# A change to a kernel

A Trainium2 kernel in Tile. Each change is traced through the code before it is run; then its result is given, and at the end why.

## The inputs

From the reference program:

~~~python
D_MODEL = 1024
BATCH = 1
SEQ = 256
DEPTH = 1
DEC_BATCH = 1
DEC_SEQ = 2048
PAST_LEN = 128
GLA_HEADS = 4
GLA_WIDTH = D_MODEL // 2
GLA_DV = GLA_WIDTH // GLA_HEADS
GLA_DK = GLA_DV // 2
GLA_KWIDTH = GLA_HEADS * GLA_DK
GLA_GATE_RANK = 16
GLA_GATE_TAU = 16.0
GLA_CHUNK = 64
SGU_HEADS = 4
SGU_WIDTH = D_MODEL // 4
SGU_HEAD_DIM = SGU_WIDTH // SGU_HEADS
SGU_CHUNK = 128
POOL_WINDOWS = (2, 4, 8, 16)
POOL_GROUPS = len(POOL_WINDOWS)
POOL_WIDTH = D_MODEL // 4
POOL_GROUP_DIM = POOL_WIDTH // POOL_GROUPS
MIX_WIDTH = GLA_WIDTH + SGU_WIDTH + POOL_WIDTH
D_FF = ((8 * D_MODEL // 3 + 127) // 128) * 128
EPS = 1e-6
IN_PARTS = (GLA_KWIDTH, GLA_KWIDTH, GLA_WIDTH, GLA_WIDTH, 2 * GLA_GATE_RANK,
            SGU_WIDTH, SGU_WIDTH, POOL_WIDTH)
IN_WIDTH = sum(IN_PARTS)
IN_SPLITS = tuple(int(s) for s in np.cumsum(IN_PARTS)[:-1])
kernel_name = "hybrid_gla_sgu_pool_encoder"
_first_inputs = setup_inputs
_narrow_inputs = setup_inputs
~~~

The reference program's inputs, by name, type and shape:

~~~text
x_prompt: float32 [1, 256, 1024]
x_sample: float32 [1, 2048, 1024]
norm1_g: float32 [1, 1024]
w_in: float32 [1, 1024, 2336]
gla_gate_w2: float32 [1, 2, 16, 256]
gla_gate_b: float32 [1, 2, 256]
gla_norm_g: float32 [1, 512]
sgu_ln_g: float32 [1, 256]
sgu_ln_b: float32 [1, 256]
sgu_w: float32 [1, 4, 128, 128]
sgu_b: float32 [1, 4, 128]
pool_w: float32 [1, 4, 64, 64]
pool_scale: float32 [1, 256]
w_o: float32 [1, 1024, 1024]
norm2_g: float32 [1, 1024]
w_ffn_in: float32 [1, 1024, 5632]
conv_w: float32 [1, 3, 2816]
conv_b: float32 [1, 2816]
w_ffn_out: float32 [1, 2816, 1024]
norm_f: float32 [1024]
~~~

## The kernel

This version passes the check below. Parts that the changes do not touch are left out, as marked.

~~~python
import heapq
from contextlib import ExitStack
import numpy as np
import concourse.bass as bass
import concourse.tile as tile
from concourse import mybir
from concourse._compat import with_exitstack
F32 = mybir.dt.float32
F32R = mybir.dt.float32r
U8 = mybir.dt.uint8
AF = mybir.ActivationFunctionType
ALU = mybir.AluOpType
PSUM = bass.MemoryType.PSUM
DRAM = bass.MemoryType.DRAM
P = 128
D = 1024
KD = D // P
S_SAMPLE = 2048
S_PROMPT = 256
T = S_SAMPLE + S_PROMPT
NT = T // P
DFF = 2816
NJ = DFF // P
EPS = 1e-6
W1C = 1312
W2C = 1024
NRAW = 4
NAO = 10
NSR = 3
NT1 = 6
NRG = 3
NX = 4
AB = dict(acc=2, sq=1, hh=2, rb=1)
HG = 4
FG = (8, 3, 6, 16, 5, 2)
FF = (3, 2, 4, 3, 1, 0)
GD0 = (2, 2, 2, 5, 2, 2)
GF0 = (1, 1, 1, 2, 1, 1)
GD1 = (2, 2, 2, 2, 2, 2)
GF1 = (1, 1, 1, 2, 1, 1)
HP = (5, 3, 3, 3)
HL = (2, 2)
BM = (12, 9, 1, 6, 3)
MAN = ("DVE", "Activation", "Pool", "SP")
G1 = (0, 512, 896, 1312)
PARTS = (4, 3, 3, 4, 4, 4)
NU = max(PARTS)
CW = 292
C_ID = 0
C_TF = 128
C_TB = 256
C_MF = 384
C_MB = 512
C_CI = 640
C_IW = 642
C_EL = 644
C_ER = 660
C_N = 676
V_G1 = 0
V_SO = 8
V_G2 = 16
V_NF = 24
V_SB = 32
V_CW = 36
V_CB = V_CW + 3 * NJ
V_N = V_CB + NJ
CH = 288
BLOCKS = [
# ... lines 69 to 72 left out
SUPERS = [(12, 4), (8, 4), (16, 2), (4, 4), (0, 4)]
class Pipe:
    def __init__(self):
        self.pos, self.n, self.heap = 0, 0, []
    def add(self, gen, delay=0):
        self.n += 1
        heapq.heappush(self.heap, (self.pos + delay, self.n, gen))
    def step(self):
        at, n, gen = heapq.heappop(self.heap)
        try:
            d = next(gen)
        except StopIteration:
            return
        heapq.heappush(self.heap, (max(at, self.pos) + d, n, gen))
    def tick(self):
        self.pos += 1
        while self.heap and self.heap[0][0] <= self.pos:
            self.step()
    def flush(self):
        while self.heap:
            self.step()
@with_exitstack
def trunk(ctx: ExitStack, tc: tile.TileContext, xT, wa, wb, gw2, gb, rows, wsT, plw, wo, w1, w2, vec, cst, yT):
    nc = tc.nc
    V, SC, GP, TE, SY = nc.vector, nc.scalar, nc.gpsimd, nc.tensor, nc.sync
    const = ctx.enter_context(tc.tile_pool(name="const", bufs=1))
    rawp = ctx.enter_context(tc.tile_pool(name="rawp", bufs=NRAW, side="right"))
    psp = ctx.enter_context(tc.tile_pool(name="psp", bufs=1, space=PSUM))
    dr = ctx.enter_context(tc.tile_pool(name="dr", bufs=1, space=DRAM))
    ctx.enter_context(tc.manual_schedule(engines={mybir.EngineType.PE}))
    def ps(name):
        return psp.tile([P, 512], F32, tag="ps", name=name, bufs=5)
    def pmt(name):
        return psp.tile([P, 512], F32, tag="pm", name=name, bufs=3)
    def rawt(name):
        return rawp.tile([P, 1024], F32, tag="raw", name=name)
    d_q = [dr.tile([P, 512], F32, name=f"dq{i}") for i in range(NT)]
    d_o = [dr.tile([P, 512], F32, name=f"do{i}") for i in range(NT)]
    d_e = [dr.tile([P, 512], F32, name=f"de{i}") for i in range(NT)]
    d_c = [dr.tile([P, 2, 2, P], F32, name=f"dc{i}") for i in range(NT)]
    d_w = [dr.tile([P, KD, P], F32, name=f"dw{c}") for c in range(KD)]
    d_x = {s: dr.tile([P, KD, n * P], F32, name=f"dx{s}") for s, n in SUPERS}
    d_h = {s: dr.tile([P, KD, n * P], F32, name=f"dh{s}") for s, n in SUPERS[:2]}
    d_b = {(b, kk): dr.tile([P, 7, CW], F32, name=f"db{b}_{kk}") for b in range(1, len(BLOCKS)) for kk in range(4)}
    cs = const.tile([P, C_N], F32, name="cs")
    vc = const.tile([P, V_N], F32, name="vc")
    ident = cs[:, C_ID:C_ID + P]
    tri = const.tile([P, 2, P], F32R, name="tri")
    msk = const.tile([P, 2, P], U8, name="msk")
    ones = const.tile([P, P], F32, name="ones")
    V.memset(ones, 1.0)
    mhalf = const.tile([P, 8], F32, name="mhalf")
    V.memset(mhalf, -0.5)
    rr = const.tile([P, NT], F32, name="rr")
    rh = const.tile([P, NT], F32, name="rh")
    cc = const.tile([P, NT, 4], F32, name="cc")
    r2 = const.tile([P, NT], F32, name="r2")
    def split(hi, lo, src, scale=None, eng=None):
        if scale is None:
            SC.activation(hi, src, AF.Copy)
            (eng or V).tensor_tensor(out=lo, in0=src, in1=hi.bitcast(F32), op=ALU.subtract)
        else:
            SC.activation(hi, src, AF.Copy, scale=scale)
            V.scalar_tensor_tensor(out=lo, in0=src, scalar=scale, in1=hi.bitcast(F32),
                                   op0=ALU.mult, op1=ALU.subtract)
    def mm3(out, lh, ll, rhs_h, rhs_l, first, last):
        TE.matmul(out, lh, rhs_h, start=first, stop=False)
        TE.matmul(out, lh, rhs_l, start=False, stop=False)
        TE.matmul(out, ll, rhs_h, start=False, stop=last)
    h4 = lambda t_: t_.rearrange("p (h d) -> p h d", h=4)
    v4 = lambda t_: t_.rearrange("p (h e d) -> p h e d", h=4, e=2)
    pipe, hpipe, hjobs = Pipe(), Pipe(), []
    SC.preload_act_table_set("natural_log_exp_and_others")
    pre = {}
    def pool(name, bufs, side=None):
        return tc.alloc_tile_pool(name=name, bufs=bufs, side=side, reuse_waits="tile")
    xpool = pool("xpool", 2)
    if True:
# ... lines 151 to 154 left out
        wh = [wp.tile([P, 2, W1C], F32R, name=f"wk{k}") for k in range(KD)]
        XW = 16 + P
        PAD = 8
        xs, post = {}, {}
        def load1(i):
            xt = xpool.tile([P, KD, P], F32, tag="xt", name="xt")
            SY.dma_start(out=xt, in_=xT[i])
            xs[i] = [xt]
        def prep1(i):
            xt = xs[i][0]
            xh = xpool.tile([P, KD, P], F32R, tag="xh", name="xh")
            xl = xpool.tile([P, KD, P], F32R, tag="xl", name="xl")
            split(xh, xl, xt)
            sq = sp.tile([P, KD, P], F32, tag="sq", name="sq", bufs=1)
            SC.activation(sq, xt, AF.Square)
            GP.tensor_tensor(out=sq[:, 0:4], in0=sq[:, 0:4], in1=sq[:, 4:8], op=ALU.add)
            GP.tensor_tensor(out=sq[:, 0:2], in0=sq[:, 0:2], in1=sq[:, 2:4], op=ALU.add)
            GP.tensor_tensor(out=sq[:, 0], in0=sq[:, 0], in1=sq[:, 1], op=ALU.add)
            xs[i] = (xh, xl, sq)
        load1(0)
        SY.dma_start(out=vc, in_=vec)
        HW1 = W1C // 2
        for k in range(KD):
            for a in range(2):
                raw = rawt("rawa")
                SY.dma_start(out=raw[:, 0:HW1], in_=wa[k][:, a * HW1:(a + 1) * HW1])
                split(wh[k][:, 0, a * HW1:(a + 1) * HW1], wh[k][:, 1, a * HW1:(a + 1) * HW1], raw[:, 0:HW1],
                      vc[:, V_G1 + k:V_G1 + k + 1])
            if k == 0:
# ... lines 184 to 187 left out
        SY.dma_start(out=cs, in_=cst)
# ... lines 189 to 195 left out
        SY.dma_start(out=zr[96:98, 0:512], in_=gb)
        zw = sp.tile([98, 512], F32R, name="zw", bufs=1)
        SC.activation(zw, zr[:, 0:512], AF.Copy)
        V.tensor_tensor(out=zw[32:64], in0=zr[32:64, 0:512], in1=zw[32:64].bitcast(F32), op=ALU.subtract)
        zl = sp.tile([98, 512], F32R, tag="qd", name="zl", bufs=1)
        V.tensor_tensor(out=zl[96:98], in0=zr[96:98, 0:512], in1=zw[96:98].bitcast(F32), op=ALU.subtract)
        SY.dma_start(out=zw[97:98].bitcast(F32), in_=zl[97:98].bitcast(F32))
        pw = sp.tile([P, 2, P], F32, name="pw", bufs=1)
        SY.dma_start(out=pw, in_=plw)
        NZ = 2
        af = [sp.tile([P, 512], F32, name=f"af{i}", bufs=1) for i in range(NZ)]
        ab = [sp.tile([P, 512], F32, name=f"ab{i}", bufs=1) for i in range(NZ)]
        for t_ in af + ab:
            GP.memset(t_, 0.0)
        lrs = [sp.tile([98, P], F32R, name=f"lrs{i}", bufs=1) for i in range(NZ)]
        for t_ in lrs:
            GP.memset(t_[96:98].bitcast(F32), 1.0)
        def stat1(i):
            pss = ps("pss")
            TE.matmul(pss[:, 0:1], xs[i][2][:, 0], ones[:, 0:1], start=True, stop=True)
            ms = sp.tile([P, 1], F32, tag="ms", name="ms")
            V.tensor_scalar(out=ms, in0=pss[:, 0:1], scalar1=1.0 / D, scalar2=EPS, op0=ALU.mult, op1=ALU.add)
            GP.tensor_tensor(out=rr[:, i:i + 1], in0=ms, in1=mhalf[:, 0:1], op=ALU.pow)
            GP.tensor_scalar(out=rh[:, i:i + 1], in0=rr[:, i:i + 1], scalar1=0.5, scalar2=None, op0=ALU.mult)
        def evac1(i, p1, pm, g):
            c0, c1 = G1[g], G1[g + 1]
            SC.activation(p1[:, c0:c1], pm[g][:, 0:c1 - c0], AF.Copy, scale=rr[:, i:i + 1])
        def main1(tiles):
            p1 = {i: sp.tile([P, W1C], F32, tag="p1", name="p1", bufs=3) for i in tiles}
            pm = {i: [(ps if n else pmt)(f"pm{g}") for g in range(3)] for n, i in enumerate(tiles)}
            def mm(i, k, g):
                xh, xl, _ = xs[i]
                c0, c1 = G1[g], G1[g + 1]
                mm3(pm[i][g][:, 0:c1 - c0], xh[:, k], xl[:, k], wh[k][:, 0, c0:c1], wh[k][:, 1, c0:c1], k == 0, k == KD - 1)
                pipe.tick()
            if tiles[0] in (0, NT - 1):
                for k in range(KD):
# ... lines 233 to 238 left out
                for n, i in enumerate(tiles):
                    for g in (2, 0, 1):
                        evac1(i, p1[i], pm[i], g)
                    pipe.add(post1(i, p1[i]), 2 + 8 * n)
            else:
                i, = tiles
                for g in (2, 0, 1):
                    for k in range(KD):
                        mm(i, k, g)
                        if g == 2 and k == 2:
                            stat1(i)
                    evac1(i, p1[i], pm[i], g)
                    if g == 2:
                        pipe.add(post1(i, p1[i]), 10 if i == 2 else 3)
        state = {}
        def post1(i, p1):
# ... lines 255 to 259 left out
            lr3 = sp.tile([P, 3, 32], F32, tag="lr3", name="lr3", bufs=1)
# ... lines 261 to 268 left out
            xp = sp.tile([P, 2, 2 * PAD + P], F32, tag="xp", name="xp", bufs=3)
# ... lines 270 to 273 left out
            e1 = sp.tile([P, 512], F32, tag="e1", name="e1", bufs=1)
# ... lines 275 to 277 left out
            la = sp.tile([P, 512], F32, tag="la", name="la", bufs=1)
            V.scalar_tensor_tensor(out=la, in0=pz, scalar=0.0, in1=e1, op0=ALU.min, op1=ALU.subtract)
            lah = sp.tile([P, 512], F32R, tag="lah", name="lah", bufs=1)
            lal = sp.tile([P, 512], F32R, tag="lal", name="lal", bufs=1)
# ... lines 282 to 303 left out
            qd = sp.tile([P, 512], F32, tag="qd", name="qd", bufs=1)
            kd = sp.tile([P, 512], F32, tag="kd", name="kd", bufs=1)
            SC.activation(qd, pg, AF.Exp)
            SC.activation(kd, pg, AF.Exp, scale=-1.0)
            ee = sp.tile([P, 4, 2], F32, tag="ee", name="ee")
# ... lines 309 to 322 left out
            qT = sp.tile([P, 512], F32, tag="qT", name="qT")
            kT = sp.tile([P, 512], F32, tag="kT", name="kT", bufs=1)
# ... lines 325 to 331 left out
            if not last_of:
                nx = sp.tile([P, 512], F32, tag="sx", name="sx")
            if first_of:
                SC.activation(nx[0:64], pu[0:64], AF.Copy)
            else:
                sx = state["sx"]
                SC.activation(sx[64:128], pu[64:128], AF.Copy)
                V.tensor_tensor(out=h4(sx), in0=h4(sx), in1=cc[:, i - 1].rearrange("p (h e) -> p h e", e=1).to_broadcast([P, 4, P]),
                                op=ALU.mult)
# ... lines 341 to 346 left out
            for e, at in ((0, a0), (1, a1)):
                pa = ps(f"pa{e}")
                for h in range(4):
                    TE.matmul(pa[:, h * P:(h + 1) * P], kT[64 * e:64 * e + 64, h * P:(h + 1) * P],
                              qT[64 * e:64 * e + 64, h * P:(h + 1) * P], start=True, stop=True)
                V.copy_predicated(h4(at), msk[:, e:e + 1].to_broadcast([P, 4, P]), h4(pa))
            at = sp.tile([P, 512], F32, tag="at", name="at", bufs=1)
# ... lines 354 to 356 left out
            for h in range(4):
                TE.matmul(po[:, h * P:(h + 1) * P], at[:, h * P:(h + 1) * P], vv[:, h], start=True, stop=True)
            os_ = sp.tile([P, 512], F32, tag="os", name="os", bufs=1)
            SC.activation(os_, po, AF.Copy)
            GP.dma_start(out=d_o[i], in_=os_)
        def pool_tile(i, xp, first, last):
            W = 2 * PAD + P
            s2 = sp.tile([P, 2, W], F32, tag="s2", name="s2", bufs=1)
            s4 = sp.tile([P, 2, W], F32, tag="s4", name="s4", bufs=1)
            s8 = sp.tile([P, W], F32, tag="s8", name="s8", bufs=1)
            s16 = sp.tile([P, W], F32, tag="s16", name="s16", bufs=1)
# ... lines 368 to 371 left out
            dd = sp.tile([P, 2, P], F32, tag="dd", name="dd", bufs=1)
            for (r0, b, sw) in ((0, 0, s2[:, 0]), (64, 0, s4[:, 0]), (0, 1, s8), (64, 1, s16)):
# ... lines 374 to 380 left out
                V.scalar_tensor_tensor(out=dd[r, b], in0=sw[r, PAD:PAD + P], scalar=cs[r, C_IW + b:C_IW + b + 1],
                                       in1=xp[r, b, PAD:PAD + P], op0=ALU.mult, op1=ALU.subtract)
            co = sp.tile([P, 2, 2, P], F32R, tag="co", name="co", bufs=1)
            split(co[:, 0], co[:, 1], dd)
            GP.dma_start(out=d_c[i], in_=co.bitcast(F32))
        def wo_prep(c):
# ... lines 387 to 394 left out
            for b in range(2):
                TE.matmul(pf[:, b * P:(b + 1) * P], pw[:, b], rv[:, 6 + b], start=True, stop=True)
            SC.activation(raw[:, 6 * P:8 * P], pf[:, 0:2 * P], AF.Copy)
            GP.dma_start(out=d_w[c], in_=rv)
        for i in range(NT):
# ... lines 400 to 403 left out
            if 2 <= i < 2 + KD:
                pipe.add(wo_prep(i - 2), 1)
            if i >= 12 and len(pre) < NRAW:
                k = len(pre)
                pre[k] = rawt("rawb")
# ... lines 409 to 414 left out
    if True:
# ... lines 416 to 419 left out
        wh = [wp.tile([P, 2, W2C], F32R, name=f"vk{k}") for k in range(KD)]
        ws = wp.tile([P, 4, P], F32, name="ws")
        rw = wp.tile([P, 512], F32, name="rw")
        xs, ld = {}, {}
        ready = pipe.pos + 34
        def hold(d):
            return max(d, ready - pipe.pos)
        def load2(i):
            xt = xpool.tile([P, KD, P], F32, tag="xt", name="xt2")
            SY.dma_start(out=xt, in_=xT[i])
            first_of, last_of = i in (0, 16), i in (15, 17)
            sl = sp2.tile([P, 512], F32, tag="sl", name="sl", bufs=3)
            if last_of:
                GP.memset(sl[64:128], 0.0)
            else:
                SY.dma_start(out=sl[64:128], in_=d_e[i][64:128])
            if first_of:
                GP.memset(sl[0:64], 0.0)
            else:
                SY.dma_start(out=sl[0:64], in_=d_e[i - 1][0:64])
            qT = sp2.tile([P, 512], F32, tag="qT", name="qT2")
            SY.dma_start(out=qT, in_=d_q[i])
            oi = sp2.tile([P, 512], F32, tag="oi", name="oi")
            SY.dma_start(out=oi, in_=d_o[i])
            xh = xpool.tile([P, KD, P], F32R, tag="xh", name="xh2")
            xl = xpool.tile([P, KD, P], F32R, tag="xl", name="xl2")
            split(xh, xl, xt)
            if not last_of:
                pv_ = ld[i + 1][0]
                for h in range(4):
                    V.scalar_tensor_tensor(out=sl[64:128, h * P:(h + 1) * P], in0=pv_[64:128, h * P:(h + 1) * P],
                                           scalar=cc[64:128, i, h:h + 1], in1=sl[64:128, h * P:(h + 1) * P],
                                           op0=ALU.mult, op1=ALU.add)
            xs[i] = (xh, xl)
            ld[i] = (sl, qT, oi)
        def gla2(i, box):
            sl, qT, oi = ld[i]
            po = ps("po2")
            for h in range(4):
                TE.matmul(po[:, h * P:(h + 1) * P], qT[:, h * P:(h + 1) * P], sl[:, h * P:(h + 1) * P], start=True, stop=True)
            V.tensor_tensor(out=oi, in0=po, in1=oi, op=ALU.add)
            sq = sp2.tile([P, 512], F32, tag="sq", name="sq2", bufs=1)
            SC.activation(sq, oi, AF.Square)
            so = sp2.tile([P, 4], F32, tag="so", name="so")
            V.tensor_reduce(out=so, in_=h4(sq), axis=mybir.AxisListType.X, op=ALU.add)
            V.tensor_scalar(out=so, in0=so, scalar1=1.0 / P, scalar2=EPS, op0=ALU.mult, op1=ALU.add)
            GP.tensor_tensor(out=so, in0=so, in1=mhalf[:, 0:4], op=ALU.pow)
            V.tensor_scalar(out=so, in0=so, scalar1=rh[:, i:i + 1], scalar2=None, op0=ALU.mult)
            box["so"] = so
            return
            yield 0
        def sgu2(i, pm, get, t0):
            uv = sp2.tile([P, 512], F32, tag="uv", name="uv")
            SC.activation(uv, pm, AF.Gelu_apprx_tanh, scale=rr[:, i:i + 1])
            bs = sp2.tile([P, 8], F32, tag="bs", name="bs")
            V.bn_stats(out=bs[:, 0:6], in_=uv[:, 256:512])
            mv = sp2.tile([P, 2], F32, tag="mv", name="mv")
            V.bn_aggr(out=mv, in_=bs[:, 0:6])
            V.tensor_scalar(out=mv[:, 1:2], in0=mv[:, 1:2], scalar1=EPS, scalar2=None, op0=ALU.add)
            GP.tensor_tensor(out=mv[:, 1:2], in0=mv[:, 1:2], in1=mhalf[:, 0:1], op=ALU.pow)
            vn = sp2.tile([P, 256], F32, tag="vn", name="vn")
            V.tensor_scalar(out=vn, in0=uv[:, 256:512], scalar1=mv[:, 0:1], scalar2=mv[:, 1:2],
                            op0=ALU.subtract, op1=ALU.mult)
            V.tensor_tensor(out=vn, in0=vn, in1=rw[:, 0:256], op=ALU.mult)
            V.tensor_tensor(out=vn, in0=vn, in1=rw[:, 256:512], op=ALU.add)
            yield 8
            pb = ps("pb")
            for h in range(4):
                TE.matmul(pb[:, h * 64:(h + 1) * 64], ws[:, h], vn[:, h * 64:(h + 1) * 64], start=True, stop=True)
            for h in range(4):
                V.scalar_tensor_tensor(out=uv[:, h * 64:(h + 1) * 64], in0=pb[:, h * 64:(h + 1) * 64],
                                       scalar=vc[:, V_SB + h:V_SB + h + 1], in1=uv[:, h * 64:(h + 1) * 64],
                                       op0=ALU.add, op1=ALU.mult)
            yield hold(4)
            mh, ml = get()
            pt = ps("ptu")
            for b in range(2):
                TE.transpose(pt[:, b * P:(b + 1) * P], uv[:, b * P:(b + 1) * P], ident)
            split(mh[:, 4:6, t0:t0 + P], ml[:, 4:6, t0:t0 + P], pt[:, 0:256].rearrange("p (b t) -> p b t", t=P))
        def gate2(i, pm, box, get, t0):
            oi, so = ld[i][2], box["so"]
            th = sp2.tile([P, 512], F32, tag="th", name="th")
            SC.activation(th, pm, AF.Tanh, scale=rh[:, i:i + 1])
            V.scalar_tensor_tensor(out=th, in0=th, scalar=1.0, in1=pm, op0=ALU.add, op1=ALU.mult)
            for h in range(4):
                V.scalar_tensor_tensor(out=th[:, h * P:(h + 1) * P], in0=oi[:, h * P:(h + 1) * P],
                                       scalar=so[:, h:h + 1], in1=th[:, h * P:(h + 1) * P], op0=ALU.mult, op1=ALU.mult)
            yield hold(6)
            mh, ml = get()
            pt = ps("ptg")
            for b in range(4):
                TE.transpose(pt[:, b * P:(b + 1) * P], th[:, b * P:(b + 1) * P], ident)
            split(mh[:, 0:4, t0:t0 + P], ml[:, 0:4, t0:t0 + P], pt.rearrange("p (b t) -> p b t", t=P))
        def pool2(i, get, t0):
            mh, ml = get()
            SY.dma_start(out=mh[:, 6:8, t0:t0 + P].bitcast(F32), in_=d_c[i][:, 0])
            SY.dma_start(out=ml[:, 6:8, t0:t0 + P].bitcast(F32), in_=d_c[i][:, 1])
            return
            yield
        def main2(i, n, get, t0):
            pipe.add(pool2(i, get, t0), hold(6))
            xh, xl = xs[i]
            box = {}
            pipe.add(gla2(i, box), 2)
            pm = [pmt(f"qm{g}") for g in range(2)]
            def mm(k, g):
                mm3(pm[g], xh[:, k], xl[:, k], wh[k][:, 0, g * 512:(g + 1) * 512], wh[k][:, 1, g * 512:(g + 1) * 512],
                    k == 0, k == KD - 1)
                hpipe.tick()
                pipe.tick()
            if n == 0:
                for k in range(KD):
                    for g in (1, 0):
                        mm(k, g)
                pipe.add(sgu2(i, pm[1], get, t0))
            else:
                for k in range(KD):
                    mm(k, 1)
                pipe.add(sgu2(i, pm[1], get, t0))
                for k in range(KD):
                    mm(k, 0)
            pipe.add(gate2(i, pm[0], box, get, t0))
        def wo_load(c):
            raws = []
            for a in range(2):
                rv = box2["acc"].tile([P, 4, P], F32, tag="wr", name="wr", bufs=2)
                SY.dma_start(out=rv, in_=d_w[c][:, 4 * a:4 * a + 4])
                raws.append(rv)
            oh = box2["o"].tile([P, KD, P], F32R, tag="oh", name="oh")
            ol = box2["o"].tile([P, KD, P], F32R, tag="ol", name="ol")
            return raws, oh, ol
        def wo_split(w, a):
            raws, oh, ol = w
            split(oh[:, 4 * a:4 * a + 4], ol[:, 4 * a:4 * a + 4], raws[a])
        def xr_load(s, m, c):
            xr = box2["o"].tile([P, 4, P], F32, tag="xr", name="xr")
            SY.dma_start(out=xr[:, 0:m], in_=xT[s:s + m, :, c].rearrange("i p t -> p i t"))
            return xr
        def stat2(s, m, acc, alloc):
            pn = ps("pn2")
            for q in range(m):
                o = q % 2 * P
                TE.matmul(pn[:, q:q + 1], acc[q // 2][:, o:o + P], ones[:, 0:1], start=True, stop=True)
            V.tensor_scalar(out=r2[:, s:s + m], in0=pn[:, 0:m], scalar1=1.0 / D, scalar2=EPS, op0=ALU.mult, op1=ALU.add)
            GP.tensor_tensor(out=r2[:, s:s + m], in0=r2[:, s:s + m], in1=mhalf[:, 0:m], op=ALU.pow)
            if s in d_h:
                hjobs.append((s, m))
                if len(hjobs) == 1:
                    hpipe.add(hmake(alloc))
            return
            yield
        def hmake(alloc):
            while hjobs:
                s, m = hjobs[0]
                for o in range(0, m * P, 256):
                    rb = alloc("rb")
                    for q in range(2):
                        i = s + o // P + q
                        SC.activation(rb[:, q * P:(q + 1) * P], ident, AF.Copy, scale=r2[:, i:i + 1])
                    yield 4
                    pr = ps("pr2")
                    TE.matmul(pr[:, 0:256], ones, rb[:, 0:256], start=True, stop=True)
                    SC.activation(rb[:, 0:256], pr[:, 0:256], AF.Copy)
                    h = {}
                    for c in range(KD + 1):
                        if c < KD:
                            h[c] = alloc("hh")[:, 0:256]
                            SY.dma_start(out=h[c], in_=d_x[s][:, c, o:o + 256])
                        if c:
                            V.scalar_tensor_tensor(out=h[c - 1], in0=h[c - 1], scalar=vc[:, V_G2 + c - 1:V_G2 + c],
# ... lines 590 to 592 left out
                        yield HG
                hjobs.pop(0)
        def store(dst, src):
            SY.dma_start(out=dst, in_=src)
            return
            yield
        def out2(s, m, get, between=None):
            mh, ml = get()
            n = m * P
            width = 256
            alloc = atmp if between else lambda name: box2["acc"].tile([P, 256], F32, tag=name, name=name, bufs=AB[name])
            acc = [alloc("acc") for _ in range(0, n, width)]
            nxt = wo_load(0), xr_load(s, m, 0)
            for a in range(2):
                wo_split(nxt[0], a)
            for c in range(KD):
                (_, oh, ol), xr = nxt
                if c + 1 < KD:
                    nxt = [wo_load(c + 1), None]
                pw_ = pmt("pw")
                for k in range(KD):
                    mm3(pw_[:, 0:n], oh[:, k], ol[:, k], mh[:, k, 0:n], ml[:, k, 0:n], k == 0, k == KD - 1)
                    if c + 1 < KD and k == 2:
                        nxt[1] = xr_load(s, m, c + 1)
                    if c + 1 < KD and k in (3, 5):
                        wo_split(nxt[0], k // 2 - 1)
                    (pipe if between else hpipe).tick()
                xf = xr.rearrange("p a t -> p (a t)")[:, 0:n]
                V.tensor_tensor(out=xf, in0=pw_[:, 0:n], in1=xf, op=ALU.add)
                if between and c + 1 < KD:
                    pipe.add(store(d_x[s][:, c], xf), 1)
                else:
                    (SY if between else GP).dma_start(out=d_x[s][:, c], in_=xf)
                for a, o in zip(acc, range(0, n, width)):
                    w = min(width, n - o)
                    if c == 0:
                        SC.activation(a[:, 0:w], xf[:, o:o + w], AF.Square)
                    else:
                        sq = alloc("sq")
                        SC.activation(sq[:, 0:w], xf[:, o:o + w], AF.Square)
                        (V if between else GP).tensor_tensor(out=a[:, 0:w], in0=a[:, 0:w], in1=sq[:, 0:w], op=ALU.add)
            pipe.add(stat2(s, m, acc, alloc), 12)
        box2 = {}
        def getter(s):
            def get():
                if "o" not in box2:
                    s1p.release()
                    box2["acc"] = pool("accp", 2, "right")
                    box2["o"] = pool("s2o", 2, "right")
                if s not in box2:
                    box2[s] = tuple(box2["o"].tile([P, KD, 512], F32R, tag=f"m{a}", name=f"m{a}", bufs=1) for a in "hl")
                return box2[s]
            return get
        seq = [(s, m, i) for s, m in SUPERS for i in reversed(range(s, s + m))]
        load2(seq[0][2])
        for k in range(KD):
            if k not in pre:
                pre[k] = rawt("rawb")
                SY.dma_start(out=pre[k], in_=wb[k])
            split(wh[k][:, 0], wh[k][:, 1], pre[k], vc[:, V_G1 + k:V_G1 + k + 1])
        SY.dma_start(out=ws, in_=wsT)
        SY.dma_start(out=rw, in_=rows.partition_broadcast(P))
        due = None
        for n, (s, m, i) in enumerate(seq):
            if i == s + m - 1:
                get = getter(s)
            if n + 1 < len(seq):
                load2(seq[n + 1][2])
            main2(i, n, get, (i - s) * P)
            if due is not None:
                out2(*due)
                due = None
            if i == s:
                due = (s, m, get)
        pipe.flush()
        s2p.release()
        w2p.release()
        xpool.release()
    with tc.manual_schedule(engines={getattr(mybir.EngineType, n) for n in MAN}):
        fb = pool("fb", 1)
        ft = pool("ft", 1)
        fa = pool("fa", 1)
        def tmp(name):
            return fu.tile([P, CW], F32, tag="t", name=name, bufs=NT1)
        def xtmp(name):
            return ft.tile([P, 2, CW], F32, tag="x", name=name, bufs=NX)
        def atmp(name):
            if name in ("acc", "rb"):
                return ft.tile([P, CW], F32, tag="ac", name=name, bufs=2)
            return ft.tile([P, CW], F32, tag="sq", name=name, bufs=2)
        def begin(gen):
            pipe.add(gen, next(gen))
        def cols_of(segs):
            col, out = 0, []
            for (base, S, s0, n) in segs:
                out.append((col, base, S, s0 - 1, s0 + n + 1))
                col += n + 2
            return col, out
        def load_cols(dst, segs, ks, src):
            for (col, base, S, lo, hi) in cols_of(segs)[1]:
                if lo < 0:
                    zero(dst[:, :, col:col + 1])
                if hi > S:
                    zero(dst[:, :, col + hi - 1 - lo:col + hi - lo])
                for s, m in SUPERS:
                    a, e = max(lo, s * P - base, 0), min(hi, (s + m) * P - base, S)
                    if a < e:
                        o = base - s * P
                        SY.dma_start(out=dst[:, :, col + a - lo:col + e - lo], in_=src[s][:, ks, o + a:o + e])
        def zero(ap):
            GP.memset(ap, 0.0)
        def width_of(blk):
            return max(cols_of(segs)[0] for segs in blk)
        def load_pair(blk, q, kk, src):
            w, segs = width_of(blk), blk[q]
            t = xtmp("xs")
            n = cols_of(segs)[0]
            if n < w:
                zero(t[:, :, n:w])
            load_cols(t, segs, slice(kk, kk + 5, 4), src)
            return t[:, :, 0:w]
        BP = dict(B11=(0, 0), B21=(0, 1), T3=(1, 0), B22=(1, 1), T1=(2, 0), T2=(2, 1), T4=(3, 0))
        PAIRS = ((0, V), (2, V), (1, GP), (3, GP))
        def btiles():
            return [fb.tile([P, 2, 2 if p < 3 else 1, 4, CW], F32R, tag=f"B{p}", name=f"B{p}") for p in range(4)]
        def hprep(blk, box):
            w = box["w"] = width_of(blk)
            B = box["B"] = btiles()
            xs = {0: [load_pair(blk, q, 0, d_h) for q in range(2)]}
            yield 4
            xs[1] = [load_pair(blk, q, 1, d_h) for q in range(2)]
            yield box["wait"]
            def put(n, kk, src, eng=None):
                p, e = BP[n]
                split(B[p][:, 0, e, kk, 0:w], B[p][:, 1, e, kk, 0:w], src, eng=eng)
            for kk in range(4):
                if 1 <= kk < 3:
                    xs[kk + 1] = [load_pair(blk, q, kk + 1, d_h) for q in range(2)]
                h = {(a, q): xs[kk][q][:, a] for q in range(2) for a in range(2)}
                put("B11", kk, h[0, 0])
                V.tensor_tensor(out=h[0, 0], in0=h[0, 1], in1=h[0, 0], op=ALU.subtract)
                GP.tensor_tensor(out=h[0, 1], in0=h[1, 1], in1=h[0, 1], op=ALU.subtract)
                put("B22", kk, h[1, 1])
                GP.tensor_tensor(out=h[1, 1], in0=h[1, 1], in1=h[0, 0], op=ALU.subtract)
                put("B21", kk, h[1, 0])
                GP.tensor_tensor(out=h[1, 0], in0=h[1, 0], in1=h[1, 1], op=ALU.subtract)
                yield HP[0]
                put("T1", kk, h[0, 0])
# ... lines 741 to 746 left out
        def bmake(bi):
# ... lines 748 to 750 left out
            for segs in blk:
                dg = atmp("rb")
                n, cols = cols_of(segs)
                if n < w:
                    zero(dg[:, n:w])
                for (col, base, S, lo, hi) in cols:
                    if lo < 0:
                        zero(dg[:, col:col + 1])
                    if hi > S:
                        zero(dg[:, col + hi - 1 - lo:col + hi - lo])
                    t = max(lo, 0)
                    while t < min(hi, S):
                        i, r = divmod(base + t, P)
                        e = min(t + P - r, hi, S)
                        SC.activation(dg[:, col + t - lo:col + e - lo], ident[:, r:r + e - t], AF.Copy, scale=r2[:, i:i + 1])
                        t = e
                rb.append(dg[:, 0:w])
            yield BM[0]
            pr = [ps("pr3") for _ in range(2)]
            for q in range(2):
                TE.matmul(pr[q][:, 0:w], ones, rb[q], start=True, stop=True)
            for q in range(2):
                SC.activation(rb[q], pr[q][:, 0:w], AF.Copy)
            for kk in range(4):
                x = [load_pair(blk, q, kk, d_x) for q in range(2)]
                yield BM[1]
                for q in range(2):
# ... lines 778 to 793 left out
        def bload(bi, box):
            w = box["w"] = width_of(BLOCKS[bi])
            B = box["B"] = btiles()
            got = {}
            def load(kk, p):
                m = 2 if p < 3 else 1
                got[kk, p] = xtmp("b")[:, 0:m, 0:w]
                SY.dma_start(out=got[kk, p], in_=d_b[bi, kk][:, 2 * p:2 * p + m, 0:w])
            for p, _ in PAIRS:
                load(0, p)
            yield box["wait"]
            for kk in range(4):
                for p, eng in PAIRS:
# ... lines 807 to 816 left out
        def loadw1(i):
            j = i % NJ
            ra, ru = rawt("rawa").rearrange("p (k n) -> p k n", k=KD), rawt("rawu").rearrange("p (k n) -> p k n", k=KD)
            SY.dma_start(out=ra, in_=w1[j][:, 0])
            SY.dma_start(out=ru, in_=w1[j][:, 1])
            rw1[i] = ra, ru
        def comb(out, a, b, o):
            if out is None:
                out = fa.tile([P, 4, P], F32, tag="sr", name="sr", bufs=NSR)
            GP.tensor_tensor(out=out, in0=a, in1=b, op=o)
            return out
        def operands():
            total = len(BLOCKS) * NJ
            def s1_of(i):
                ru = rw1[i][1]
                return comb(None, ru[:, 0:4], ru[:, 4:8], ALU.add)
            s1 = s1_of(0)
            s2 = comb(None, s1, rw1[0][0][:, 0:4], ALU.subtract)
            for i in range(total):
                ra, ru = rw1.pop(i)
                A = fw[i] = {}
                def op(n, src, eng=None):
                    A[n] = fa.tile([P, 2, 4, P], F32R, tag="ao", name=n, bufs=NAO)
                    split(A[n][:, 0], A[n][:, 1], src, eng=eng)
# ... lines 841 to 863 left out
        def astep(n=1):
            for _ in range(n):
                next(ops, None)
        def lead(n, d):
            for _ in range(n):
                astep()
                yield d
        def ffn1(i, j, box, us):
# ... lines 872 to 888 left out
            def add(out, a, b):
                V.tensor_tensor(out=out, in0=a, in1=b, op=ALU.add)
            cw = lambda e: vc[:, V_CW + e * NJ + j:V_CW + e * NJ + j + 1]
            out = us[j] = {}
            def gate(q, a, up, d):
# ... lines 894 to 904 left out
                uh = fu.tile([P, CW - 2], F32R, tag="uh", name="uh", bufs=2 * NU + 2)
                ul = fu.tile([P, CW - 2], F32R, tag="ul", name="ul", bufs=2 * NU + 2)
# ... lines 907 to 930 left out
        def loadw2(job):
            j0, n, c, t = job
            gr[job] = fu.tile([P, NU, P], F32, tag="rg", name="rg", bufs=NRG)[:, 0:n]
            SY.dma_start(out=gr[job], in_=w2[c][:, j0:j0 + n])
        def prepw2(job):
            rv, n = gr.pop(job), job[1]
            gh = fu.tile([P, NU, P], F32R, tag="gh", name="gh", bufs=2)
            gl = fu.tile([P, NU, P], F32R, tag="gl", name="gl", bufs=2)
            gw[job] = gh, gl
            SC.activation(gh[:, 0:n], rv, AF.Copy)
            yield 2
            V.tensor_tensor(out=gl[:, 0:n], in0=rv, in1=gh[:, 0:n].bitcast(F32), op=ALU.subtract)
        def before(jobs):
            yield 1
            loadw2(jobs[0])
            loadw2(jobs[1])
            yield 12
            begin(prepw2(jobs[0]))
            yield 5
            begin(prepw2(jobs[1]))
            yield 2
            loadw2(jobs[2])
            loadw2(jobs[3])
        def sqadd(acc, src, no, g=None):
            if acc[1]:
                s = atmp("sq")[:, 0:no]
                SC.activation(s, src, AF.Square)
                yield 2
                (GP if g is None else V).tensor_tensor(out=acc[0], in0=acc[0], in1=s, op=ALU.add)
            else:
                SC.activation(acc[0], src, AF.Square)
                acc[1] = True
            if g is not None:
                SC.activation(src, src, AF.Copy, scale=g)
        def ffn2(jobs, t, sel, xs, us, no, accs=None, scaled=False):
            j0, n, c, _ = jobs[t]
            gh, gl = gw.pop(jobs[t])
# ... lines 968 to 985 left out
        def load2f(segs, q, w):
            x2 = fu.tile([P, KD, CW], F32, tag=f"x2{q}", name="x2")
            n = cols_of(segs)[0]
            if n < w:
                zero(x2[:, :, n:w])
            load_cols(x2, segs, slice(0, KD), d_x)
            return x2
        def finish(blk, q, xs, no, acc, gaps, nxt=None):
# ... lines 994 to 1001 left out
            r = ft.tile([P, 4], F32, tag="rt", name="rt", bufs=2)
# ... lines 1003 to 1025 left out
        def starts_of(no):
            return list(range(0, no - P + 1, P)) + [no - P]
        def last_norm(blk, q, xs, no, acc):
# ... lines 1029 to 1037 left out
            r = ft.tile([P, 4], F32, tag="rt", name="rt", bufs=2)
# ... lines 1039 to 1058 left out
        starts = [sum(PARTS[:q]) for q in range(len(PARTS))]
        box = {"wait": 8}
        loadw1(0)
        loadw1(1)
# ... lines 1063 to 1070 left out
        xs = {q: load2f(segs, q, box["w"]) for q, segs in enumerate(BLOCKS[0])}
# ... lines 1072 to 1106 left out
                    def nxt(q=q, nx=nx, segs=BLOCKS[bi + 1][q], w=nbox["w"]):
                        nx[q] = load2f(segs, q, w)
# ... lines 1109 to 1135 left out
def kernel(**inputs):
# ... lines 1137 to 1162 left out
    so = np.concatenate([g["gla_norm_g"][0], np.ones(256, f), g["pool_scale"][0]])
# ... lines 1164 to 1170 left out
    args = [nc.dram_tensor(f"in_{n}", a.shape, mybir.dt.from_np(a.dtype), kind="ExternalInput").ap() for n, a in arrays.items()]
    y = nc.dram_tensor("out_y", (P, KD, T), F32, kind="ExternalOutput").ap()
# ... lines 1173 to 1180 left out
~~~

## The check

Each version is built for the chip and then run in the instruction-level simulator with its race detector on. The run must end, and the outputs must be finite and agree with the reference within bounds. A version can fail by a data race, a semaphore race, a deadlock, NaN or inf, wrong values, a read of memory that it has not written, or a refusal by the build. The simulator fills memory that was never written with NaN and refuses most reads of bytes that still belong to an earlier tile. Tile gives a tile its slot at its first write; tiles of one tag take their slots in the order in which the code first writes them, while other ready work may be reordered; a deadlock over slots is found when the kernel is built.

## Change 1, to the kernel above

~~~diff
--- before.py
+++ after.py
@@ -32,6 +32,7 @@
 NX = 4
 AB = dict(acc=2, sq=1, hh=2, rb=1)
 HG = 4
+S2 = (8, 2, 1)
 FG = (8, 3, 6, 16, 5, 2)
 FF = (3, 2, 4, 3, 1, 0)
 GD0 = (2, 2, 2, 5, 2, 2)
@@ -141,7 +142,7 @@
         TE.matmul(out, ll, rhs_h, start=False, stop=last)
     h4 = lambda t_: t_.rearrange("p (h d) -> p h d", h=4)
     v4 = lambda t_: t_.rearrange("p (h e d) -> p h e d", h=4, e=2)
-    pipe, hpipe, hjobs = Pipe(), Pipe(), []
+    pipe, hpipe, opipe, hjobs = Pipe(), Pipe(), Pipe(), []
     SC.preload_act_table_set("natural_log_exp_and_others")
     pre = {}
     def pool(name, bufs, side=None):
@@ -443,73 +444,95 @@
             SY.dma_start(out=oi, in_=d_o[i])
             xh = xpool.tile([P, KD, P], F32R, tag="xh", name="xh2")
             xl = xpool.tile([P, KD, P], F32R, tag="xl", name="xl2")
-            split(xh, xl, xt)
+            xs[i] = (xh, xl)
+            ld[i] = (sl, qT, oi)
+            yield S2[0]
+            SC.activation(xh, xt, AF.Copy)
+            yield S2[1]
+            V.tensor_tensor(out=xl, in0=xt, in1=xh.bitcast(F32), op=ALU.subtract)
+            yield S2[2]
             if not last_of:
                 pv_ = ld[i + 1][0]
                 for h in range(4):
                     V.scalar_tensor_tensor(out=sl[64:128, h * P:(h + 1) * P], in0=pv_[64:128, h * P:(h + 1) * P],
                                            scalar=cc[64:128, i, h:h + 1], in1=sl[64:128, h * P:(h + 1) * P],
                                            op0=ALU.mult, op1=ALU.add)
-            xs[i] = (xh, xl)
-            ld[i] = (sl, qT, oi)
         def gla2(i, box):
             sl, qT, oi = ld[i]
             po = ps("po2")
             for h in range(4):
                 TE.matmul(po[:, h * P:(h + 1) * P], qT[:, h * P:(h + 1) * P], sl[:, h * P:(h + 1) * P], start=True, stop=True)
+            yield 1
             V.tensor_tensor(out=oi, in0=po, in1=oi, op=ALU.add)
+            yield 1
             sq = sp2.tile([P, 512], F32, tag="sq", name="sq2", bufs=1)
             SC.activation(sq, oi, AF.Square)
+            yield 1
             so = sp2.tile([P, 4], F32, tag="so", name="so")
             V.tensor_reduce(out=so, in_=h4(sq), axis=mybir.AxisListType.X, op=ALU.add)
             V.tensor_scalar(out=so, in0=so, scalar1=1.0 / P, scalar2=EPS, op0=ALU.mult, op1=ALU.add)
+            yield 1
             GP.tensor_tensor(out=so, in0=so, in1=mhalf[:, 0:4], op=ALU.pow)
+            yield 2
             V.tensor_scalar(out=so, in0=so, scalar1=rh[:, i:i + 1], scalar2=None, op0=ALU.mult)
             box["so"] = so
-            return
-            yield 0
         def sgu2(i, pm, get, t0):
             uv = sp2.tile([P, 512], F32, tag="uv", name="uv")
             SC.activation(uv, pm, AF.Gelu_apprx_tanh, scale=rr[:, i:i + 1])
+            yield 1
             bs = sp2.tile([P, 8], F32, tag="bs", name="bs")
             V.bn_stats(out=bs[:, 0:6], in_=uv[:, 256:512])
             mv = sp2.tile([P, 2], F32, tag="mv", name="mv")
             V.bn_aggr(out=mv, in_=bs[:, 0:6])
             V.tensor_scalar(out=mv[:, 1:2], in0=mv[:, 1:2], scalar1=EPS, scalar2=None, op0=ALU.add)
+            yield 1
             GP.tensor_tensor(out=mv[:, 1:2], in0=mv[:, 1:2], in1=mhalf[:, 0:1], op=ALU.pow)
+            yield 2
             vn = sp2.tile([P, 256], F32, tag="vn", name="vn")
             V.tensor_scalar(out=vn, in0=uv[:, 256:512], scalar1=mv[:, 0:1], scalar2=mv[:, 1:2],
                             op0=ALU.subtract, op1=ALU.mult)
             V.tensor_tensor(out=vn, in0=vn, in1=rw[:, 0:256], op=ALU.mult)
             V.tensor_tensor(out=vn, in0=vn, in1=rw[:, 256:512], op=ALU.add)
-            yield 8
+            yield 4
             pb = ps("pb")
             for h in range(4):
                 TE.matmul(pb[:, h * 64:(h + 1) * 64], ws[:, h], vn[:, h * 64:(h + 1) * 64], start=True, stop=True)
+            yield 1
             for h in range(4):
                 V.scalar_tensor_tensor(out=uv[:, h * 64:(h + 1) * 64], in0=pb[:, h * 64:(h + 1) * 64],
                                        scalar=vc[:, V_SB + h:V_SB + h + 1], in1=uv[:, h * 64:(h + 1) * 64],
                                        op0=ALU.add, op1=ALU.mult)
-            yield hold(4)
+            yield hold(3)
             mh, ml = get()
             pt = ps("ptu")
             for b in range(2):
                 TE.transpose(pt[:, b * P:(b + 1) * P], uv[:, b * P:(b + 1) * P], ident)
-            split(mh[:, 4:6, t0:t0 + P], ml[:, 4:6, t0:t0 + P], pt[:, 0:256].rearrange("p (b t) -> p b t", t=P))
+            yield 1
+            hi, src = mh[:, 4:6, t0:t0 + P], pt[:, 0:256].rearrange("p (b t) -> p b t", t=P)
+            SC.activation(hi, src, AF.Copy)
+            yield 1
+            V.tensor_tensor(out=ml[:, 4:6, t0:t0 + P], in0=src, in1=hi.bitcast(F32), op=ALU.subtract)
         def gate2(i, pm, box, get, t0):
-            oi, so = ld[i][2], box["so"]
+            oi = ld[i][2]
             th = sp2.tile([P, 512], F32, tag="th", name="th")
             SC.activation(th, pm, AF.Tanh, scale=rh[:, i:i + 1])
+            yield 1
             V.scalar_tensor_tensor(out=th, in0=th, scalar=1.0, in1=pm, op0=ALU.add, op1=ALU.mult)
+            yield 1
+            so = box["so"]
             for h in range(4):
                 V.scalar_tensor_tensor(out=th[:, h * P:(h + 1) * P], in0=oi[:, h * P:(h + 1) * P],
                                        scalar=so[:, h:h + 1], in1=th[:, h * P:(h + 1) * P], op0=ALU.mult, op1=ALU.mult)
-            yield hold(6)
+            yield hold(4)
             mh, ml = get()
             pt = ps("ptg")
             for b in range(4):
                 TE.transpose(pt[:, b * P:(b + 1) * P], th[:, b * P:(b + 1) * P], ident)
-            split(mh[:, 0:4, t0:t0 + P], ml[:, 0:4, t0:t0 + P], pt.rearrange("p (b t) -> p b t", t=P))
+            yield 1
+            hi, src = mh[:, 0:4, t0:t0 + P], pt.rearrange("p (b t) -> p b t", t=P)
+            SC.activation(hi, src, AF.Copy)
+            yield 1
+            V.tensor_tensor(out=ml[:, 0:4, t0:t0 + P], in0=src, in1=hi.bitcast(F32), op=ALU.subtract)
         def pool2(i, get, t0):
             mh, ml = get()
             SY.dma_start(out=mh[:, 6:8, t0:t0 + P].bitcast(F32), in_=d_c[i][:, 0])
@@ -517,7 +540,6 @@
             return
             yield
         def main2(i, n, get, t0):
-            pipe.add(pool2(i, get, t0), hold(6))
             xh, xl = xs[i]
             box = {}
             pipe.add(gla2(i, box), 2)
@@ -530,6 +552,8 @@
             if n == 0:
                 for k in range(KD):
                     for g in (1, 0):
+                        if g and k + 2 < KD:
+                            w2prep(k + 2)
                         mm(k, g)
                 pipe.add(sgu2(i, pm[1], get, t0))
             else:
@@ -539,6 +563,7 @@
                 for k in range(KD):
                     mm(k, 0)
             pipe.add(gate2(i, pm[0], box, get, t0))
+            pipe.add(pool2(i, get, t0), hold(6))
         def wo_load(c):
             raws = []
             for a in range(2):
@@ -616,13 +641,14 @@
                         nxt[1] = xr_load(s, m, c + 1)
                     if c + 1 < KD and k in (3, 5):
                         wo_split(nxt[0], k // 2 - 1)
+                    opipe.tick()
                     (pipe if between else hpipe).tick()
                 xf = xr.rearrange("p a t -> p (a t)")[:, 0:n]
                 V.tensor_tensor(out=xf, in0=pw_[:, 0:n], in1=xf, op=ALU.add)
-                if between and c + 1 < KD:
-                    pipe.add(store(d_x[s][:, c], xf), 1)
+                if c + 1 < KD:
+                    opipe.add(store(d_x[s][:, c], xf), 1)
                 else:
-                    (SY if between else GP).dma_start(out=d_x[s][:, c], in_=xf)
+                    SY.dma_start(out=d_x[s][:, c], in_=xf)
                 for a, o in zip(acc, range(0, n, width)):
                     w = min(width, n - o)
                     if c == 0:
@@ -630,7 +656,7 @@
                     else:
                         sq = alloc("sq")
                         SC.activation(sq[:, 0:w], xf[:, o:o + w], AF.Square)
-                        (V if between else GP).tensor_tensor(out=a[:, 0:w], in0=a[:, 0:w], in1=sq[:, 0:w], op=ALU.add)
+                        V.tensor_tensor(out=a[:, 0:w], in0=a[:, 0:w], in1=sq[:, 0:w], op=ALU.add)
             pipe.add(stat2(s, m, acc, alloc), 12)
         box2 = {}
         def getter(s):
@@ -644,20 +670,25 @@
                 return box2[s]
             return get
         seq = [(s, m, i) for s, m in SUPERS for i in reversed(range(s, s + m))]
-        load2(seq[0][2])
-        for k in range(KD):
+        def w2prep(k):
             if k not in pre:
                 pre[k] = rawt("rawb")
                 SY.dma_start(out=pre[k], in_=wb[k])
             split(wh[k][:, 0], wh[k][:, 1], pre[k], vc[:, V_G1 + k:V_G1 + k + 1])
+        for _ in load2(seq[0][2]):
+            pass
+        for k in range(2):
+            w2prep(k)
         SY.dma_start(out=ws, in_=wsT)
         SY.dma_start(out=rw, in_=rows.partition_broadcast(P))
         due = None
         for n, (s, m, i) in enumerate(seq):
             if i == s + m - 1:
                 get = getter(s)
+            if n == 1:
+                ctx.enter_context(tc.manual_schedule(engines={getattr(mybir.EngineType, e) for e in MAN}))
             if n + 1 < len(seq):
-                load2(seq[n + 1][2])
+                pipe.add(load2(seq[n + 1][2]))
             main2(i, n, get, (i - s) * P)
             if due is not None:
                 out2(*due)
@@ -668,7 +699,7 @@
         s2p.release()
         w2p.release()
         xpool.release()
-    with tc.manual_schedule(engines={getattr(mybir.EngineType, n) for n in MAN}):
+    if True:
         fb = pool("fb", 1)
         ft = pool("ft", 1)
         fa = pool("fa", 1)
~~~

### Trace

1. The diff, hunk by hunk.
   - `S2 = (8, 2, 1)` is added: delays only.
   - `opipe` is a third `Pipe`.
   - `load2` becomes a generator with three yields (tags `xt`, `sl`, `qT`, `oi`, `xh`, `xl`). `xs[i]` and `ld[i]` are set before the first yield.
   - `gla2`, `sgu2` and `gate2` get more yields, so PSUM tag `ps` (5 banks) and tags `oi`, `so`, `uv`, `th` live over ticks. `split` is written out.
   - `pool2` is added at the end of `main2`. `w2prep(k + 2)` goes into the n == 0 loop (tags `raw`, `vk`).
   - `out2`: stores go to `opipe` or `SY`, and the accumulate goes to `V`.
   - `manual_schedule` for DVE, Activation, Pool and SP is entered at n == 1 instead of at the feed-forward part.

2. Is `xs[i+1]` set before `main2` reads `xh, xl = xs[i]`? `pipe.add(load2(...))` has delay 0, and `main2` makes 16 calls of `mm`, each with one `pipe.tick()`. With position 0 at entry, segment one runs at tick 1. `max(at, self.pos) + d` then puts the cast of `xh` at 9, `xl` at 11 and the `sl` update at 12. All are emitted before the next `main2`, whose `gla2` reads `sl` at its tick 2. For n = 0, tile 14 is prepared this way. For the last tile nothing is added, and tile 15 is drained by `for _ in load2(seq[0][2]): pass`. Names and bytes are in place.

3. Does the state `pv_ = ld[i + 1][0]` survive three `sl` slots? The order is 15..8, 17, 16, 7... At `load2(7)`, the live tiles are 8 (read at tick 12) and 16 (read by `gla2` at tick 2). Tile 17 had its last readers in `main2(17)`: `gla2` at tick 2 and the `load2(16)` update at tick 12. One slot is therefore free if slots come from the free pool. At `load2(17)`, only 8 is live. The set of live tiles fits three slots.

4. Is `so` ready when `gate2` fetches it? `gla2` runs at ticks 2 (matmul), 3 (add), 4 (square), 5 (reduce), 6 (pow) and 8 (`box["so"] = so`). `gate2` is added after tick 16 and reads `box["so"]` in its third segment, tick 19. The key exists, and `oi` has been updated at tick 3.

5. Weights for n == 0: `w2prep(0)` and `w2prep(1)` come first. In the loop g = 1 comes first, so k = 0 prepares 2, k = 2 prepares 4 and k = 5 prepares 7. `mm(k, g)` always finds `wh[k]` written. `pre[4]` needs a `raw` slot out of 4, and `pre[0]` was split long before. `ws` and `rw` are loaded before the loop. No gap remains.

6. With five engines in program order, does any first write wait on something that is stuck behind it? Take `oi`; the pool's depth is in left-out lines, so take 2 as the tight case. `oi(i+1)` is loaded on SP at tick 1 of `main2(i)`, while `gate2(i-1)` reads `oi(i-1)` on DVE at tick 3. SP waits for DVE here, so a cycle needs DVE work of ticks 1 to 3 that depends on a later SP instruction. From the third tile on, that work is as follows (for the second tile the `sgu2` statistics, which need only the Gelu of tick 1, stand in place of the bias step):
   - the `sgu2(i-1)` bias step, which needs the `pb` matmul;
   - `th` times `pm`, which needs the tanh of tick 1;
   - `oi = po + oi` of tile i, whose `qT` and `sl` were loaded in the previous `main2`.

   A `hmake` step that falls there uses `h[c - 1]`, loaded at least `HG = 4` ticks earlier, ahead of the waiting SP copy. No edge returns to SP, so the wait ends.

7. The other tags in the same light:
   - `xh(i+1)` at tick 9 replaces `xh(i-1)`, finished with `main2(i-1)`. `uv(i)` starts at tick 9, and `uv(i-1)` ends at tick 5.
   - For the first tiles, `uv(15)` lives from 17 to the held position 34, `uv(14)` starts at 25 and `uv(13)` at 41: two live. `th(15)` runs 17 to 34, `th(14)` starts at 33 and `th(13)` at 49: two again.
   - `pm`: from the third tile on, at the start of `main2(i)`, only `pm[0]` of tile i-1 is unread, until tick 2. The first half needs one more bank, and the second comes at tick 8, so 3 banks suffice. During `out2`, `pm[0]` stays held because `pipe` does not tick, and `pw` alternates over the other two.
   - `ps`: `pb` 1-2, `po2` 2-3, `ptu` 5-6-7, `ptg` 7-8-9, plus `pn2` or `pr2`; this is well under 5 in steady state. `pr2` is read in the segment that writes it.

8. `m{a}` has `bufs=1`. Does a tile of the next super try to write it before `out2` reads the old one? `out2` of super 12 follows `main2(11)`. `sgu2(11)` is added at tick 8 and steps at 9, 10, 11, 13, 17, 18 and 21. `gate2(11)` gets its tile at 23. The old `pool2` at tick 6 would have asked too early for an in-order SP queue. It now runs at 22, one `main2` later and after `out2`. In the other direction, tile 12 finishes at ticks 7 (`sgu2`), 9 (`gate2`) and 6 (`pool2`) of `main2(11)`, before `out2` is emitted. Super 16 has only two tiles: `out2` of super 8 follows `main2(17)`, and `pool2(17)` runs in `main2(16)`. Super 0 ends in `pipe.flush()`. Every order is consistent.

9. Is the stage-one pool released too early? `ready = pipe.pos + 34`, and ticks per tile are unchanged. `pool2(15)` now gets `hold(6)` = max(6, 18), i.e. 34. `gate2(15)` at 19 gets 15 and `sgu2(15)` at 26 gets 8, again 34. The first `get()` with `s1p.release()` stays at 34. The tail of `post1` that straddles the manual entry is in lines left out, so its bufs=1 tags are not judged.

10. `opipe`: the store of step c is added at position p with delay 1 and leaves at the first `opipe.tick()` of step c+1. c = 6 leaves in c = 7, and c = 7 is issued directly, so nothing is lost even without a flush. `xr` for c+1 is loaded at k == 2 into the slot of c-1, whose store left at k == 0 on the same SP queue. The Trainium skill, "DMA: Bandwidth & Descriptors", says same-queue placement does not order DMAs, so the slot's completion wait does it, and Tile generates that wait. `wr` tiles of c+1 reuse slots split during c-1, and `oh` reuses that of c-1. No cycle appears between SP, Activation, DVE and PE.

11. Legality: `V.tensor_tensor(... in0=src, in1=hi.bitcast(F32))` has one PSUM input and one SBUF input, within the limit that the Trainium skill's "PSUM — Partial Sum Buffer" gives for VectorE. GpSimd gets no PSUM operand. No new tile or size is added, so space stands. `hmake` runs on `hpipe`; `hh` (2) and `rb` (1) are reused only after readers emitted earlier.

12. Entering `manual_schedule` through `ctx` at n == 1 nests it inside the PE one and unwinds last in, first out. The feed-forward part keeps the same mode, as its `with` becomes `if True`.

13. Weighing: no printed line gives a wrong value, a missing write or a closed wait cycle. The riskiest access is the early first write of `oi(i+1)` under in-order SP. It is closed by `so = box["so"]` and its multiply at tick 3, which depend on nothing queued later on SP. The remaining doubt is the unseen `post1` tail at the switch to manual order, where a deadlock would be the likely form. The forecast is a pass.

Verdict before the run: it passes the check (chance of passing: 75 in 100).

### Result

The version passed the check.

## Why change 1 passed

A near version deadlocked:

~~~text
DeadlockException: Deadlock detected!
Tile mh_4629 (needed by I-4631, InstDMACopy from kernel.py::538) is waiting for a slot of tag 'mh' (without tag= or offset=, a tile's tag is its name) of pool 's2o' (bufs=1); all of that tag's slots are held by mh_4331.
If the tiles on a line above must be live at the same time, raise bufs= for their tag or give some of them another tag.
  line 1204, in kernel: with tile.TileContext(nc) as tc:
~~~

From that version to this one:

~~~diff
--- before.py
+++ after.py
@@ -541,5 +541,4 @@
             yield
         def main2(i, n, get, t0):
-            pipe.add(pool2(i, get, t0), hold(6))
             xh, xl = xs[i]
             box = {}
@@ -565,4 +564,5 @@
                     mm(k, 0)
             pipe.add(gate2(i, pm[0], box, get, t0))
+            pipe.add(pool2(i, get, t0), hold(6))
         def wo_load(c):
             raws = []
~~~

The fragile place is tag `mh`, `bufs=1`. The loop calls `main2` for the first tile of a new super before `out2(*due)`, which holds the last reads of the old super's `mh` and `ml`.

The near version called `pipe.add(pool2(i, get, t0), hold(6))` at the head of `main2`, so past the initial hold its copy into the new tile was written at tick 6 of 16. From n == 1, `manual_schedule` keeps SP, PE and the others in written order. The copy waits for the slot, while later SP work, such as the `wr` and `xr` loads that `out2` needs, stands behind it. The message shows that wait: a DMA copy needs `mh_4629`, and `mh_4331` holds the only slot. That these are supers 8 and 12, and the exact chain back, is likely.

With the call at the end of `main2`, it is added after tick 16 and runs at tick 22, in the following `main2`, after `out2`. `sgu2` asks at 21 and `gate2` at 23, also after it.

The kernel before the change had the early call too, but only PE was in manual order there, so other engines' ready work could be reordered past the copy. The deciding rule is from the code and the message: in written order, a one-slot tag's next first write must follow the old tile's last read if that read needs work that stands behind the write on its engine.

On a chip. No chip run of this version is shown, and a pass in the simulator leaves that open.

The trace in hindsight. The forecast was right. Step 8 decided it: it put the old `pool2` request at tick 6, "too early for an in-order SP queue", and the new one at 22, after `out2`. The near run bears this out. Step 13 ranked `oi` as the riskiest access, whereas the near run broke at `mh`. Step 6 assumed two `oi` slots, since the pool's depth is not printed, and touched the partly unseen `hmake`; step 11 rests on `hmake` as well. Step 9 left the `post1` tail open; the pass settles that the build finds no slot cycle there.

To carry over. When engines move from free to manual order, check for each one-slot tag that the next tile's first write, counted in ticks, is written after the code that last reads the old tile, here after `out2`.
